# Two-layer adaLN network: attention, retention and an MLP in each layer

A Trainium2 kernel in Tile, and a series of changes to it. Each change is traced through the code, then its result is given.

Weights stream in the order of `PLAN`: `fill` loads pairs of pieces on the sync queue, and `pump` splits each piece that is not of an `ada` unit into a rounded high part and a remainder in at most `SLOTS` live pairs. `gemm` forms each product from three matmuls per k-tile, outside `attention` into a two-bank `pp` tile, and vector, scalar and gpsimd instructions evacuate and normalise. The modulation vectors land in `mod`, by units of the plan that run as closures in `self.later`, and for the late columns by the generator `ada_late`; `step` advances both between matrix products. Tile orders every read after the write that precedes it in the code, so a column of `mod` has to be written in the code before its reader. While `self.quiet` is set, `step` does nothing and `pump` starts no unit.

## The inputs

The reference program's inputs, by name, type and shape:

~~~text
x_prompt: float32 [1, 128, 1024]
x_sample: float32 [1, 512, 1024]
c: float32 [1, 1024]
cache_l0_attn_k: float32 [1, 128, 2, 64]
cache_l0_attn_v: float32 [1, 128, 2, 64]
cache_l0_swa_k: float32 [1, 128, 2, 64]
cache_l0_swa_v: float32 [1, 128, 2, 64]
state_l1_ret_fwd: float32 [1, 4, 256, 512]
state_l1_ret_bwd: float32 [1, 4, 256, 512]
c_ctx: float32 [1024]
l0_ada_w: float32 [1024, 6144]
l0_ada_b: float32 [6144]
l0_norm_mix: float32 [1024]
l0_norm_mlp: float32 [1024]
l0_w_in: float32 [1024, 1536]
l0_q_norm: float32 [64]
l0_k_norm: float32 [64]
l0_sink: float32 [8]
l0_w_out: float32 [1024, 1024]
l0_mlp_w1: float32 [1024, 4096]
l0_mlp_w2: float32 [4096, 1024]
l1_ada_w: float32 [1024, 6144]
l1_ada_b: float32 [6144]
l1_norm_mix: float32 [1024]
l1_norm_mlp: float32 [1024]
l1_w_in: float32 [1024, 6144]
l1_ret_decay_fwd: float32 [4]
l1_ret_decay_bwd: float32 [4]
l1_ret_gn: float32 [4, 512]
l1_w_out: float32 [2048, 1024]
l1_mlp_w1: float32 [1024, 4096]
l1_mlp_w2: float32 [4096, 1024]
final_norm: float32 [1024]
~~~

## The kernel

This version passes the check below. Parts that the changes do not touch are left out, as marked.

~~~python
from contextlib import ExitStack
import concourse.bass as bass
import concourse.tile as tile
from concourse import mybir
F32 = mybir.dt.float32
F32R = mybir.dt.float32r
ACTF = mybir.ActivationFunctionType
ALU = mybir.AluOpType
AX = mybir.AxisListType
P = 128
NT = 640
HALF = 320
KT = 8
SUB = 1024
SLOTS = 4
RAWS = 2
EPS = 1e-6
MASKED = -1e30
def columns(*widths):
    at, n = {}, 0
    for name, w in widths:
        at[name] = (n, n + w)
        n += w
    return at, n
VC, NVEC = columns(("cond", 16), ("nmix0", 16), ("nmlp0", 16), ("nmix1", 16), ("nmlp1", 16), ("nfin", 8),
                   ("adab", 192), ("gn", 16), ("qg", 1), ("kg", 1), ("sink", 8), ("dec", 8), ("pos", 2))
CC, NCON = columns(("ident", 128), ("blk", 128), ("perm", 128), ("cos", 512), ("sin", 512))
MC, NMASK = columns(("prev", 128), ("next", 128))
RC, NRC = columns(("row", 896), ("cosr", 8), ("sinr", 8), ("cosc", 64), ("sinc", 64))
def plan():
    out = []
    def ada(l, j, u):
        out.extend([("ada", l, j, u, 0), ("ada", l, j, u, 1)])
    for u in range(4):
        for j in (1, 0):
            ada(0, j, u)
    out += [("win0", n) for n in (4, 5, 10, 11, 0, 1, 2, 3, 6, 7, 8, 9)]
    for j in (2, 4, 3):
        for u in range(4):
            ada(0, j, u)
    out += [("wout0", r, n) for r in range(2) for n in range(4)]
    def mlp(l):
        m = [("w1", l, n) for n in range(8)]
        for c in range(4):
            if c < 3:
                m.append(("w1", l, 8 * (c + 1)))
                m += [("w2", l, c, n) for n in range(8)]
                m += [("w1", l, 8 * (c + 1) + n) for n in range(1, 8)]
            else:
                m += [("w2o", l, r, n) for r in (6, 7) for n in range(4)]
        return m
    out += mlp(0)
    q = [[("wq", h, 0), ("wq", h, 1), ("wk", h, 0), ("wk", h, 1)] for h in range(4)]
    for h in range(4):
        out += q[h] if h == 0 else q[h][1:]
        out += [("wv", h, s) for s in range(4)] + [("st", h, s) for s in range(2)]
        out += [("wg", h, n) for n in range(4)]
        if h < 3:
            out.append(q[h + 1][0])
        out += [("wout1", h, n) for n in range(4)]
    out += mlp(1)
    assert len(out) % 2 == 0
    for i, s in enumerate(out):
        if s[0] == "ada":
            assert i % 2 == s[4]
    return out
PLAN = plan()
LATE = [(0, 5, c) for c in range(2)] + [(1, j, c) for j in (1, 0, 2, 4, 3, 5) for c in range(2)]
class OView:
    def __init__(self, g, base):
        self.g, self.base = g, base
    def __getitem__(self, at):
        p, k, s = at
        return self.g[p, self.base + 2 * (k % 4) + k // 4, s]
class Prog:
    def __init__(self, ctx, tc, ins, outs):
        self.tc, self.nc, self.ins, self.outs = tc, tc.nc, ins, outs
        pool = lambda name, bufs, **k: ctx.enter_context(tc.tile_pool(name=name, bufs=bufs, **k))
        self.const = pool("const", 1)
        self.wraw = pool("wraw", RAWS)
        self.wsp = pool("wsp", SLOTS)
        self.tmp = pool("tmp", 4)
        self.nrm = pool("nrm", 1)
        self.small = pool("small", 4)
        self.raws = {}
        self.dma_at = 16
        self.pos = 16
        self.live = []
        self.first = 0
        self.taken = 0
        self.held = 0
        self.later = []
        self.room = True
        self.side = iter(())
        self.quiet = False
    def fill(self):
        while self.dma_at < len(PLAN) and self.dma_at < (self.pos // 2 + RAWS) * 2:
            t = self.wraw.tile([P, 2 * SUB], F32, tag="wr", name="wr")
            i = self.dma_at
            self.nc.sync.dma_start(
                out=t.rearrange("p (s n) -> p s n", s=2),
                in_=self.ins["w"][i:i + 2].rearrange("s p n -> p s n"),
            )
            self.raws[i // 2] = t
            self.dma_at += 2
    def pump(self, n=1, ada_pe=False):
        nc = self.nc
        while n > 0 and self.pos < len(PLAN):
            i = self.pos
            what = PLAN[i]
            raw = self.raws[i // 2]
            if what[0] == "ada":
                if self.later or self.quiet:
                    return
                (self.ada_pe if ada_pe else self.ada_dve)(raw, *what[1:4], self.unit_done)
                return
            else:
                if self.held >= SLOTS:
                    return
                r = raw[:, (i % 2) * SUB:(i % 2 + 1) * SUB]
                hi = self.wsp.tile([P, SUB], F32R, tag="wh", name="wh")
                lo = self.wsp.tile([P, SUB], F32R, tag="wl", name="wl")
                nc.scalar.copy(hi, r)
                nc.vector.tensor_tensor(lo, r, hi.bitcast(F32), ALU.subtract)
                self.live.append((what, hi, lo))
                self.held += 1
                self.pos += 1
            self.fill()
            n -= 1
    def unit_done(self):
        self.pos += 2
        self.fill()
    def take(self, *what):
        while not self.live:
            self.flush()
            self.pump()
        got, hi, lo = self.live.pop(0)
        assert got == what, (got, what)
        return hi, lo
    def done(self, n=1):
        self.held -= n
        self.room = True
        self.pump(2)
        self.step(2)
    def ada_out(self, ps, acc, l, j, u):
        nc = self.nc
        nc.scalar.copy(acc[:2, 0:256], ps[0:2, 0:256])
        def turn():
            for i in range(2):
                nc.tensor.transpose(ps[:, 256 + 2 * i:258 + 2 * i], acc[:2, 128 * i:128 * i + 128],
                                    self.ident[:2, :2])
            n = 8 * j + 2 * u
            b = VC["adab"][0] + 2 * (48 * l + n)
            nc.vector.tensor_tensor(
                self.mod[:, l, 2 * n:2 * n + 4], ps[:, 256:260], self.vec[:, b:b + 4], ALU.add
            )
        self.later.append(turn)
    def step(self, n=1):
        while n > 0 and not self.quiet:
            if self.later:
                self.later.pop(0)()
            elif self.room and next(self.side, None):
                self.room = False
            n -= 1
    def flush(self):
        assert not (self.later and self.quiet)
        while self.later:
            self.step()
    def ada_pe(self, raw, l, j, u, done):
        nc = self.nc
        acc = self.ada_tile.tile([P, 512], F32, tag="ada", name="acc")
        ps = self.ada_ps()
        def some(k):
            def go():
                for kt in (k, k + 1):
                    nc.tensor.matmul(
                        ps[0:2, 0:256], self.scond[:, 2 * kt:2 * kt + 2], raw[:, 256 * kt:256 * kt + 256],
                        start=kt == 0, stop=kt == KT - 1,
                    )
                if k == 6:
                    done()
                    self.ada_out(ps, acc, l, j, u)
            return go
        self.later += [some(k) for k in range(0, KT, 2)]
    def ada_dve(self, raw, l, j, u, done):
        nc = self.nc
        acc = self.ada_tile.tile([P, 512], F32, tag="ada", name="acc")
        def some(k):
            def go():
                for kt in (k, k + 1):
                    for c in range(2):
                        a = acc[:, 256 * c:256 * c + 256]
                        w = raw[:, 256 * kt:256 * kt + 256]
                        s = self.scond[:, 2 * kt + c:2 * kt + c + 1]
                        if kt == 0:
                            nc.vector.tensor_scalar(a, w, s, None, ALU.mult)
                        else:
                            nc.vector.scalar_tensor_tensor(a, w, s, a, ALU.mult, ALU.add)
                if k == 6:
                    done()
            return go
        def add():
            ps = self.ada_ps()
            for c in range(2):
                nc.tensor.matmul(
                    ps[0:2, 0:256], self.pick[:, 2 * c:2 * c + 2], acc[:, 256 * c:256 * c + 256],
                    start=c == 0, stop=c == 1,
                )
            self.ada_out(ps, acc, l, j, u)
        self.later += [some(k) for k in range(0, KT, 2)] + [add]
    def ada_late(self, mp):
        nc = self.nc
        raws = {}
        def load(i):
            if i < 2 * len(LATE):
                t = mp.tile([P, 2 * SUB], F32, tag="la", name="la", bufs=2)
                nc.sync.dma_start(out=t, in_=self.ins["wl"][i])
                raws[i] = t
        load(0)
        load(1)
        for i, (l, j, b) in enumerate(LATE):
            acc = mp.tile([P, 1024], F32, tag="lacc", name="acc")
            for k in range(KT):
                raw = raws[2 * i + k // 4]
                for c in range(2):
                    a = acc[:, 512 * c:512 * c + 512]
                    w = raw[:, 512 * (k % 4):512 * (k % 4) + 512]
                    s = self.scond[:, 2 * k + c:2 * k + c + 1]
                    if k == 0:
                        nc.vector.tensor_scalar(a, w, s, None, ALU.mult)
                    else:
                        nc.vector.scalar_tensor_tensor(a, w, s, a, ALU.mult, ALU.add)
                if k % 4 == 3:
                    load(2 * i + k // 4 + 2)
                yield
            hi = mp.tile([P, 1024], F32R, tag="lhi", name="lhi")
            lo = mp.tile([P, 1024], F32R, tag="llo", name="llo")
            self.split(hi, lo, acc)
            yield True
            ps = self.pp()
            for n, t in enumerate((hi, lo)):
                for c in range(2):
                    nc.tensor.matmul(ps[0:2, 0:512], self.pickr[:, 2 * c:2 * c + 2], t[:, 512 * c:512 * c + 512],
                                     start=n == 0 and c == 0, stop=n == 1 and c == 1)
            nc.scalar.copy(acc[:2, 0:512], ps[0:2, 0:512])
            yield True
            for c in range(4):
                nc.tensor.transpose(ps[:, 512 + 2 * c:514 + 2 * c], acc[:2, 128 * c:128 * c + 128],
                                    self.ident[:2, :2])
            n = 8 * j + 4 * b
            o = VC["adab"][0] + 2 * (48 * l + n)
            nc.vector.tensor_tensor(
                self.mod[:, l, 2 * n:2 * n + 8], ps[:, 512:520], self.vec[:, o:o + 8], ALU.add
            )
            yield
    def ada_ps(self):
        return self.pp()
    def pp(self):
        return self.ps["pp"].tile([P, 1024], F32, tag="pp", name="pp")
    def modc(self, l, j):
        return self.mod[:, l, 16 * j:16 * j + 16]
    def gain(self, l, j, name):
        a = self.gains[l, j]
        self.nc.vector.scalar_tensor_tensor(a, self.modc(l, j), 1.0, self.vcol(name), ALU.add, ALU.mult)
        return a
    def vcol(self, name):
        return self.vec[:, VC[name][0]:VC[name][1]]
    def acc_new(self):
        return self.nrm.tile([P, HALF], F32, tag="acc", name="acc")
    def sq_acc(self, acc, kt, half):
        nc = self.nc
        x = self.xT[:, kt, HALF * half:HALF * half + HALF]
        if kt == 0:
            nc.scalar.activation(acc, x, ACTF.Square)
        else:
            sq = self.tmp.tile([P, NT], F32, tag="t", name="sq")
            nc.scalar.activation(sq[:, :HALF], x, ACTF.Square)
            nc.gpsimd.tensor_tensor(acc, acc, sq[:, :HALF], ALU.add)
    def rsqrt(self, out, ps, v, scale=1.0):
        nc = self.nc
        nc.scalar.activation(v, ps, ACTF.Identity, bias=self.eps, scale=scale)
        nc.scalar.activation(out, v, ACTF.Abs_reciprocal_sqrt)
        nc.vector.tensor_tensor(v, v, out, ALU.mult)
        nc.vector.scalar_tensor_tensor(v, v, -0.5, out, ALU.mult, ALU.mult)
        nc.vector.scalar_tensor_tensor(out, v, 1.5, out, ALU.add, ALU.mult)
    def rstd(self, acc, ps):
        self.nc.tensor.matmul(ps, self.ones, acc, start=True, stop=True)
        v = self.tmp.tile([P, NT], F32, tag="t", name="v")
        r = self.nrm.tile([P, HALF], F32, tag="rstd", name="rstd")
        self.rsqrt(r, ps, v[:, :HALF])
        return r
    def pieces(self, half):
        return ((0, 128, 0), (128, HALF, 1)) if half == 0 else ((HALF, NT, 1),)
    def modulate(self, ha, a, b, r, half):
        nc = self.nc
        s = slice(HALF * half, HALF * half + HALF)
        last = None
        for kt in range(KT + 1):
            if kt < KT:
                t = self.tmp.tile([P, NT], F32, tag="t", name="t")[:, :HALF]
                nc.vector.tensor_tensor(t, self.xT[:, kt, s], r, ALU.mult)
                for p, e, c in self.pieces(half):
                    k = 2 * kt + c
                    u = t[:, p - s.start:e - s.start]
                    nc.scalar.activation(u, u, ACTF.Identity, bias=b[:, k:k + 1], scale=a[:, k:k + 1])
                nc.scalar.copy(ha[:, kt, s], t)
            if last is not None:
                nc.vector.tensor_tensor(ha[:, KT + kt - 1, s], last, ha[:, kt - 1, s].bitcast(F32), ALU.subtract)
            last = t
            yield
    def mm(self, out, wh, wl, rh, rl, start, stop):
        mm = self.nc.tensor.matmul
        n = range(len(out))
        for i in n:
            mm(out[i], wh, rh[i], start=start, stop=False)
        for i in n:
            mm(out[i], wh, rl[i], start=False, stop=False)
        for i in n:
            mm(out[i], wl, rh[i], start=False, stop=stop)
    def gemm(self, outs, halves, hi, lo, col, act, kts, ko, start=True, stop=True):
        for j, kt in enumerate(kts):
            c = col(j)
            sl = [slice(HALF * h, HALF * h + HALF) for h in halves]
            self.mm(
                outs, hi[:, c:c + P], lo[:, c:c + P], [act[:, kt, s] for s in sl], [act[:, ko + kt, s] for s in sl],
                start and j == 0, stop and j == len(kts) - 1,
            )
    def gemm_in(self, ps, hi, lo, ha, halves=(0, 1)):
        outs = [ps[:, 512 * h:512 * h + HALF] for h in halves]
        self.gemm(outs, halves, hi, lo, lambda j: P * j, ha, range(KT), KT)
    def both(self, ps):
        return ps.rearrange("p (b n) -> p b n", b=2)[:, :, :HALF]
    def two(self, t):
        return t.rearrange("p (b n) -> p b n", b=2)
    def residual(self, kt, half, ps, g):
        o = HALF * half
        for s, e, c in self.pieces(half):
            k = 2 * kt + c
            x = self.xT[:, kt, s:e]
            self.nc.vector.scalar_tensor_tensor(x, ps[:, s - o:e - o], g[:, k:k + 1], x, ALU.mult, ALU.add)
    def residual_both(self, kt, ps, g):
        for h in range(2):
            self.residual(kt, h, ps[:, 512 * h:512 * h + HALF], g)
    def last_piece(self, names, act, kts, ko, g, modulate):
        self.flush()
        self.quiet = True
        ws = []
        acc = mod = None
        for half in range(2):
            for i, name in enumerate(names):
                if half == 0:
                    ws.append(self.take(*name))
                hi, lo = ws[i]
                ps = self.pp()
                for m in range(2):
                    self.gemm([ps[:, 512 * m:512 * m + HALF]], [half], hi, lo,
                              lambda j: 256 * j + 128 * m, act, kts, ko)
                if half == 1:
                    if i == 0:
                        mod = modulate(self.rstd(acc, self.pp()[:, :HALF]), 0)
                    self.done()
                    for _ in range(2 if i < 3 else 9):
                        next(mod, None)
                if i == 0:
                    acc = self.acc_new()
                for m in range(2):
                    self.residual(2 * i + m, half, ps[:, 512 * m:512 * m + HALF], g)
                    self.sq_acc(acc, 2 * i + m, half)
        self.quiet = False
        return lambda room: modulate(self.rstd(acc, room), 1)
    def first_group(self, names, ha, second, epilogue):
        self.quiet = True
        w = [self.take(*n) for n in names]
# ... lines 374 to 384 left out
    def scope(self, name, side="right", bufs=1):
        s = ExitStack()
        p = s.enter_context(self.tc.tile_pool(name=name, bufs=bufs, side=side))
        return p, s.close
    def psums(self, name, **tags):
        s = ExitStack()
        return {t: s.enter_context(self.tc.tile_pool(name=name + t, bufs=b, space=bass.MemoryType.PSUM))
                for t, b in tags.items()}, s.close
    def run(self):
        with self.tc.manual_schedule():
            second = self.layer0(self.boot())
            second = self.mlp(0, second)
            second = self.retention(second)
            for _ in self.mlp(1, second)(self.pp()[:, :HALF]):
                pass
    def boot(self):
        nc, ins = self.nc, self.ins
        c = self.const
        self.vec = c.tile([P, NVEC], F32, name="vec")
        nc.sync.dma_start(out=self.vec, in_=ins["vec"])
        self.ident = c.tile([P, P], F32, name="ident")
        nc.sync.dma_start(out=self.ident, in_=ins["con"][:, 0:P])
        self.xT = c.tile([P, KT, NT], F32, name="xT")
        self.ones = c.tile([P, P], F32, name="ones")
        nc.vector.memset(self.ones, 1.0 / 1024)
        self.eps = c.tile([P, 1], F32, name="eps")
        nc.vector.memset(self.eps, EPS)
        self.pick = c.tile([P, 4], F32, name="pick")
        nc.vector.memset(self.pick, 0.0)
        nc.vector.memset(self.pick[:, 0:1], 1.0)
        nc.vector.memset(self.pick[:, 3:4], 1.0)
        self.pickr = c.tile([P, 4], F32R, name="pickr")
        nc.scalar.copy(self.pickr, self.pick)
        self.mod = c.tile([P, 2, 96], F32, name="mod")
        self.gains = {(l, j): c.tile([P, 16], F32, name=f"a{l}{j}") for l in range(2) for j in (1, 4)}
        self.scond = c.tile([P, 16], F32, name="scond")
        nc.scalar.activation(self.scond, self.vcol("cond"), ACTF.Silu)
        self.ps, self.close_ps = self.psums("pp0", pp=4)
        hp, self.close_ha = self.scope("ha0", side="left")
        ha = hp.tile([P, 16, NT], F32R, name="ha")
        bp, close = self.scope("boot", bufs=5)
        self.ada_tile = bp
        xn = bp.tile([P, KT, NT], F32, name="xn", bufs=1)
# ... lines 428 to 430 left out
        def load(i):
            t = bp.tile([P, 2 * SUB], F32, name="raw")
            nc.sync.dma_start(out=t.rearrange("p (s n) -> p s n", s=2),
                              in_=ins["w"][2 * i:2 * i + 2].rearrange("s p n -> p s n"))
            raw.append(t)
        for i in range(5):
            load(i)
        acc, r = (bp.tile([P, NT], F32, name=k, bufs=1) for k in ("acc", "r"))
        for kt in range(KT):
            sq = acc
            if kt:
                sq = self.tmp.tile([P, NT], F32, tag="t", name="sq")
# ... lines 443 to 449 left out
        def low(kt, t):
            nc.vector.tensor_tensor(ha[:, KT + kt], t, ha[:, kt].bitcast(F32), ALU.subtract)
        for i in range(8):
# ... lines 453 to 463 left out
            if i == 1:
# ... lines 465 to 468 left out
                v = self.tmp.tile([P, NT], F32, tag="t", name="v")
# ... lines 470 to 487 left out
    def layer0(self, ha):
        nc, ins = self.nc, self.ins
        kv, close_kv = self.scope("kv")
        self.con = kv.tile([P, NCON - P], F32, name="con")
        nc.gpsimd.dma_start(out=self.con, in_=ins["con"][:, P:NCON])
        self.kh = [kv.tile([P, 768], F32R, name=f"kh{i}") for i in range(4)]
        self.kl = [kv.tile([P, 768], F32R, name=f"kl{i}") for i in range(4)]
        self.v = kv.tile([P, 6, 4, 128], F32R, name="v")
        self.g = kv.tile([P, 16, NT], F32R, name="gq")
# ... lines 497 to 506 left out
        self.ha = hp.tile([P, 16, NT], F32R, name="ha")
# ... lines 508 to 513 left out
        return second
    def cons(self, name):
        a, b = CC[name]
        return self.con[:, a - P:b - P]
    def put_k(self, r, g, cols):
        nc = self.nc
        for i in range(2):
            own, other = slice(64 * i, 64 * i + 64), slice(64 - 64 * i, 128 - 64 * i)
            kh, kl = self.kh[2 * g + i], self.kl[2 * g + i]
            nc.scalar.copy(kh[own, cols], r[own])
            nc.scalar.copy(kh[other, cols], r[own])
            nc.vector.tensor_tensor(kl[own, cols], r[own], kh[own, cols].bitcast(F32), ALU.subtract)
            nc.vector.tensor_copy(kl[other, cols], kl[own, cols].bitcast(F32))
    def ctx_kv(self):
        nc = self.nc
        for g in range(2):
            k = self.tmp.tile([P, NT], F32, tag="t", name="kc")
            nc.gpsimd.dma_start(out=k[:, :128], in_=self.ins["kctx"][g])
            nc.gpsimd.dma_start(out=k[:, 128:256], in_=self.ins["vctx"][g])
            self.put_k(k[:, :128], g, slice(640, 768))
            vc = self.two(k[:, 128:256])
            vh = self.v[:, 5, 2 * g:2 * g + 2, 0:64]
            nc.scalar.copy(vh, vc)
            nc.vector.tensor_tensor(self.v[:, 5, 2 * g:2 * g + 2, 64:128], vc, vh.bitcast(F32), ALU.subtract)
    def head_norm(self, ps, gain):
        nc = self.nc
        r = self.tmp.tile([P, NT], F32, tag="t", name="r")
        y = self.tmp.tile([P, NT], F32, tag="t", name="y")
        nc.scalar.activation(self.two(r), self.both(ps), ACTF.Square)
        ms = self.pp()
        for h in range(2):
            nc.tensor.matmul(ms[:, 512 * h:512 * h + HALF], self.cons("blk"), r[:, HALF * h:HALF * h + HALF],
                             start=True, stop=True)
        self.rsqrt(self.two(y), self.both(ms), self.two(r))
        nc.vector.scalar_tensor_tensor(self.two(r), self.both(ps), gain, self.two(y), ALU.mult, ALU.mult)
        return r, y
    def rope(self, r, t):
        nc = self.nc
        sw = self.pp()
        x = r[:, 128:NT]
        nc.tensor.matmul(sw[:, :512], self.cons("perm"), x, start=True, stop=True)
        nc.vector.tensor_tensor(x, x, self.cons("cos"), ALU.mult)
        nc.vector.tensor_tensor(t[:, :512], sw[:, :512], self.cons("sin"), ALU.mult)
        nc.vector.tensor_tensor(x, x, t[:, :512], ALU.add)
    def in_proj0(self, ha):
        nc = self.nc
        pend = None
        for n in (4, 5, 10, 11, 0, 1, 2, 3, 6, 7, 8, 9):
            hi, lo = self.take("win0", n)
            ps = self.pp()
            self.gemm_in(ps, hi, lo, ha)
            if pend is not None:
                self.in_epilogue0(*pend)
            self.done()
            pend = (n, ps)
        self.in_epilogue0(*pend)
    def in_epilogue0(self, n, ps):
        nc = self.nc
        g = int(n >= 6)
        if n in (5, 11):
            r = self.tmp.tile([P, NT], F32, tag="t", name="r")
            nc.scalar.copy(self.two(r), self.both(ps))
            nc.gpsimd.dma_start(out=self.outs["v0"][g], in_=r[:, :128])
            vt = self.pp()
            for t in range(5):
                nc.tensor.transpose(vt[:, 128 * t:128 * t + 128], r[:, 128 * t:128 * t + 128], self.ident)
            s = vt[:, :640].rearrange("p (t n) -> p t n", t=5)
            for i in range(2):
                vh = self.v[:, 0:5, 2 * g + i, 0:64]
                src = s[:, :, 64 * i:64 * i + 64]
                nc.scalar.copy(vh, src)
                nc.vector.tensor_tensor(self.v[:, 0:5, 2 * g + i, 64:128], src, vh.bitcast(F32), ALU.subtract)
            return
        if g == 0:
            r, t = self.head_norm(ps, self.vcol("qg" if n < 4 else "kg"))
        else:
            r = self.tmp.tile([P, NT], F32, tag="t", name="r")
            t = self.tmp.tile([P, NT], F32, tag="t", name="t")
            nc.scalar.copy(self.two(r), self.both(ps))
        if n in (4, 10):
            nc.gpsimd.dma_start(out=self.outs["k0"][g], in_=r[:, :128])
        self.rope(r, t)
        if n in (4, 10):
            self.put_k(r, g, slice(0, 640))
            return
        s = 2 * (n if n < 4 else n - 2)
        nc.scalar.copy(self.g[0:64, s], r[0:64])
        nc.scalar.copy(self.g[64:128, s + 1], r[64:128])
        nc.vector.tensor_tensor(self.g[64:128, s], r[0:64], self.g[0:64, s].bitcast(F32), ALU.subtract)
        nc.vector.tensor_tensor(self.g[0:64, s + 1], r[64:128], self.g[64:128, s + 1].bitcast(F32), ALU.subtract)
    def smalls(self, *names):
        return [self.small.tile([P, 4], F32, tag=n, name=n) for n in names]
    def scores(self, out, h, q, keys, start=True, stop=True):
        g = h // 4
        nc = self.nc
        nc.tensor.matmul(out, self.g[:, h, q], self.kh[g][:, keys], start=start, stop=False)
        nc.tensor.matmul(out, self.g[:, h, q], self.kl[g][:, keys], start=False, stop=stop)
    def split(self, hi, lo, src):
        self.nc.scalar.copy(hi, src)
        self.nc.vector.tensor_tensor(lo, src, hi.bitcast(F32), ALU.subtract)
    def spans(self, h, t):
        if h < 8:
            return [(128, 512, 0), (640, 128, 512)]
        b0, b1 = max(t - 1, 0), min(t + 1, 3)
        n = 128 * (b1 - b0 + 1)
        if b1 == 3:
            return [(128 + 128 * b0, n + 128, 0)]
        return [(128 + 128 * b0, n, 0), (640, 128, n)]
    def qk(self, h, t):
        nc = self.nc
        s = self.ps["s"].tile([P, 1024], F32, tag="s", name="s")
# ... lines 625 to 640 left out
    def t_step(self, h, b, ts, ps):
        pt = self.ps["t"].tile([P, 512], F32, tag="t", name="pt")
        for j, t in enumerate(ts):
            if h < 8:
                c = 128 * b
            else:
                b0, b1 = max(t - 1, 0), min(t + 1, 3)
                c = 128 * (b1 - b0 + 1) if b == 4 else 128 * (b - b0)
            self.nc.tensor.transpose(pt[:, 128 * j:128 * j + 128], ps[t][:, c:c + 128], self.ident)
        return pt[:, :128 * len(ts)]
    def pv_step(self, pv, h, i, b, ts, hi, lo):
        nc = self.nc
        c = slice(128 * ts[0], 128 * ts[-1] + 128)
        w = self.v[:, 1 + b, h // 4, :]
        nc.tensor.matmul(pv[:, c], w, hi, start=i == 0, stop=False)
        nc.tensor.matmul(pv[:, c], w, lo, start=False, stop=i == 4)
    def o_step(self, pv, h, o):
        nc = self.nc
        u = self.tmp.tile([P, NT], F32, tag="t", name="u")
        nc.scalar.copy(u[0:64, :512], pv[64:128])
        p0 = 64 * (h % 2)
        nc.vector.tensor_tensor(o[p0:p0 + 64], pv[0:64], u[0:64, :512], ALU.add)
        if h % 2:
            f = h - 1
            self.split(self.g[:, f, 128:NT], self.g[:, f + 1, 128:NT], o)
    def blocks(self, h):
        every = [0, 1, 2, 3]
        return [(4, every)] + [(b, every if h < 8 else [t for t in every if abs(t - b) < 2]) for b in every]
    def timeline(self, fill):
# ... lines 670 to 674 left out
        def tile_at(tau):
            h, t = (tau + 1) // 5 + 1, (tau + 1) % 5
            return (h, t) if t < 4 and 0 <= h < n else None
        sc = {}
        for tau in range(-6, 5 * n + 2):
# ... lines 680 to 689 left out
            if before:
                h, t = before
                p = self.attp.tile([P, NT], F32, tag="p", name="p", bufs=8)
                s = sc.pop(before)
                p = p[:, :s.shape[1]]
                den[before] = self.small.tile([P, 1], F32, tag="den", name="den")
                nc.scalar.activation(p, s, ACTF.Exp, bias=neg[before], scale=0.125, accum_out=den[before])
                if h >= 8:
                    es[before] = self.small.tile([P, 1], F32, tag="es", name="es")
# ... lines 699 to 701 left out
            if cur:
                h, i = cur
                w = 128 * len(ts)
                hi = self.attp.tile([P, 512], F32R, tag="th", name="th", bufs=4)[:, :w]
                lo = self.attp.tile([P, 512], F32R, tag="tl", name="tl", bufs=4)[:, :w]
                nc.scalar.copy(hi, pt)
                turned[cur] = (*self.blocks(h)[i], hi, lo)
            if now:
                mx = self.small.tile([P, 1], F32, tag="mx", name="mx")
# ... lines 711 to 715 left out
            if now:
                h, t = now
                neg[now] = self.small.tile([P, 1], F32, tag="neg", name="neg")
# ... lines 719 to 732 left out
            if last:
                h, i = last
                if i == 0:
                    pvs[h] = self.ps["v"].tile([P, 512], F32, tag="v", name="pv")
                    if h % 2 == 0:
                        o = self.attp.tile([P, 512], F32, tag="o", name="o")
# ... lines 739 to 743 left out
    def prompt(self, g):
        nc = self.nc
        mx, neg, den, es = self.smalls("mx", "neg", "den", "es")
        s = self.ps["t"].tile([P, 512], F32, tag="t", name="s")
        p = self.tmp.tile([P, NT], F32, tag="t", name="p")
# ... lines 749 to 771 left out
        pt = self.ps["t"].tile([P, 512], F32, tag="t", name="pt")
# ... lines 773 to 775 left out
        hi = self.attp.tile([P, 512], F32R, tag="th", name="th", bufs=4)
        lo = self.attp.tile([P, 512], F32R, tag="tl", name="tl", bufs=4)
        self.split(hi, lo, pt)
        yield
        pv = self.ps["t"].tile([P, 512], F32, tag="t", name="pv")
        nc.tensor.matmul(pv, self.v[:, 0, g, :], hi, start=True, stop=False)
        nc.tensor.matmul(pv, self.v[:, 0, g, :], lo, start=False, stop=True)
        u = self.tmp.tile([P, NT], F32, tag="t", name="u")
        nc.scalar.copy(u[0:64, :512], pv[64:128])
        o = self.tmp.tile([P, NT], F32, tag="t", name="o")
# ... lines 786 to 794 left out
    def attention(self, ap):
        nc, ins = self.nc, self.ins
        self.attp = ap
        self.nsink = ap.tile([P, 8], F32, name="nsink")
        nc.vector.tensor_scalar(self.nsink, self.vcol("sink"), -1.0, None, ALU.mult)
        self.identr = ap.tile([P, P], F32R, name="identr")
        nc.scalar.copy(self.identr, self.ident)
        self.mask = ap.tile([P, NMASK], F32R, name="mask")
        m = self.tmp.tile([P, NT], F32, tag="t", name="m")
# ... lines 804 to 806 left out
        self.ada_ps = lambda: self.ps["t"].tile([P, 512], F32, tag="t", name="x")
        def ada(n):
            for _ in range(n):
                if PLAN[self.pos][0] != "ada":
                    return
                self.pump(1, ada_pe=True)
                while self.later:
                    self.step()
                    yield
        def out_piece():
# ... lines 817 to 819 left out
            for n in range(4):
                hi, lo = self.take("wout0", 0, n)
                for m in range(2):
                    for half in range(2):
                        x = self.ps["t"].tile([P, 512], F32, tag="t", name="x")
# ... lines 825 to 830 left out
        def wait(tau):
            while self.tau < tau:
                yield
        def fills():
            yield from self.prompt(0)
            yield from ada(8)
            yield from self.prompt(1)
            yield from ada(4)
            yield from wait(43)
            yield from out_piece()
            yield from self.prompt(2)
            yield from self.prompt(3)
        fill = fills()
        self.timeline(fill)
        for _ in fill:
            pass
        self.ada_ps = self.pp
    def mlp(self, l, second):
        nc = self.nc
        mp, close = self.scope(f"mlp{l}")
        g = mp.tile([P, 16, NT], F32R, name="g")
        g2 = self.modc(l, 5)
        if l == 0:
            self.side = self.ada_late(mp)
        def hidden(n, ps):
            r = mp.tile([P, NT], F32, tag="r", name="r", bufs=2)
            s = mp.tile([P, NT], F32, tag="s", name="s", bufs=2)
            self.step(2)
            nc.scalar.activation(self.two(r), self.both(ps), ACTF.Relu)
            nc.scalar.activation(s, r, ACTF.Square)
            self.split(g[:, n], g[:, KT + n], s)
        def w1(n):
            ps = self.pp()
            self.gemm_in(ps, *self.take("w1", l, n), self.ha)
            self.done()
            return ps
        self.first_group([("w1", l, n) for n in range(4)], self.ha, second, hidden)
        for n in range(4, 8):
            hidden(n, w1(n))
        for c in range(3):
            ahead = w1(8 * (c + 1))
            for n in range(8):
                ps = self.pp()
                self.gemm_in(ps, *self.take("w2", l, c, n), g)
                self.done()
                self.residual_both(n, ps, g2)
                self.step(2)
            hidden(0, ahead)
            self.step(2)
            for n in range(1, 8):
                hidden(n, w1(8 * (c + 1) + n))
        for n in range(4):
            hi, lo = self.take("w2o", l, 6, n)
            for m in range(2):
                ps = self.pp()
                self.gemm([ps[:, :HALF], ps[:, 512:512 + HALF]], (0, 1), hi, lo, lambda j: 256 * j + 128 * m,
                          g, range(4), KT)
                if m:
                    self.done()
                self.residual_both(2 * n + m, ps, g2)
        for _ in self.side:
            pass
        if l == 0:
            a, b = self.gain(1, 1, "nmix1"), self.modc(1, 0)
            then = lambda r, half: self.modulate(self.ha, a, b, r, half)
        else:
            then = self.final
        second = self.last_piece([("w2o", l, 7, n) for n in range(4)], g, range(4, 8), KT, g2, then)
        close()
        return second
# ... lines 901 to 910 left out
    def log_sigmoid(self, lg, t):
        nc = self.nc
        rp = self.rp
        e, z, q = (rp.tile([P, 8], F32, name=n) for n in ("lse", "lsz", "lsq"))
# ... lines 915 to 928 left out
    def retention(self, second):
# ... lines 930 to 932 left out
        self.rc = rp.tile([P, NRC], F32, name="rc")
        nc.gpsimd.dma_start(out=self.rc, in_=ins["rc"])
        self.qk = rp.tile([P, 8, NT], F32R, name="qk")
        self.rv = rp.tile([P, 5, 2, 512], F32R, name="rv")
        self.at = rp.tile([P, 4, 2, 512], F32R, name="at")
        self.atp = rp.tile([P, 2, 128], F32R, name="atp")
        self.o = rp.tile([P, 4, NT], F32, name="o")
        self.toep = rp.tile([P, 896], F32, name="toep")
        self.decf = rp.tile([P, 512], F32, name="decf")
        self.decb = rp.tile([P, 512], F32, name="decb")
        self.kp = rp.tile([P, 2, 128], F32, name="kp")
        self.lg = rp.tile([P, 8], F32, name="lg")
        self.wst = rp.tile([P, 8], F32, name="wst")
# ... lines 946 to 986 left out
    def rcon(self, name):
        a, b = RC[name]
        return self.rc[:, a:b]
    def qk_epilogue(self, i, ps):
        nc = self.nc
        r = self.tmp.tile([P, NT], F32, tag="t", name="r")
        sw = self.tmp.tile([P, NT], F32, tag="t", name="sw")
# ... lines 994 to 1010 left out
    def decays(self, h):
# ... lines 1012 to 1015 left out
        for c in (slice(0, 448), slice(448, 896)):
            t = self.toep[:, c]
            a = self.tmp.tile([P, NT], F32, tag="t", name="a")[:, :448]
# ... lines 1019 to 1060 left out
    def new_states(self, h):
        nc = self.nc
        for d in range(2):
# ... lines 1064 to 1068 left out
            for i in range(2):
                t = self.tmp.tile([P, NT], F32, tag="t", name="st")
                nc.scalar.copy(t[:, :512], ps[:, 512 * i:512 * i + 512])
                nc.gpsimd.dma_start(out=self.outs["st"][d, h, 128 * i:128 * i + 128], in_=t[:, :512])
    def ret_scores(self):
        nc = self.nc
        n = slice(128, NT)
        for jp in range(3):
            ps = self.pp()
            for jj in range(2):
# ... lines 1079 to 1088 left out
                t = self.tmp.tile([P, NT], F32, tag="t", name="att")
# ... lines 1090 to 1093 left out
    def ret_values(self, h):
# ... lines 1095 to 1098 left out
        ss = [self.nrm.tile([P, HALF], F32, tag=k, name="ss") for k in ("acc", "rstd")]
        for dv in range(4):
# ... lines 1101 to 1113 left out
            t1, t2 = (self.tmp.tile([P, NT], F32, tag="t", name=k) for k in ("t1", "t2"))
# ... lines 1115 to 1122 left out
            else:
                sq = self.tmp.tile([P, NT], F32, tag="t", name="sq")
# ... lines 1125 to 1128 left out
    def gate(self, h):
        nc = self.nc
        b = VC["gn"][0] + 4 * h
        for n in range(4):
# ... lines 1133 to 1135 left out
            if n == 0:
# ... lines 1137 to 1139 left out
                v, y = (self.tmp.tile([P, NT], F32, tag="t", name=k) for k in ("v", "y"))
# ... lines 1141 to 1145 left out
            sg = self.tmp.tile([P, NT], F32, tag="t", name="sg")
            nc.scalar.activation(self.two(sg), self.both(ps), ACTF.Silu)
            nc.vector.tensor_tensor(o, o, sg, ALU.mult)
            self.split(self.qk[:, n], self.qk[:, 4 + n], o)
def program(tc, ins, outs):
    with ExitStack() as ctx:
        p = Prog(ctx, tc, ins, outs)
        p.run()
        p.close_ps()
        p.close_ha()
def layout(a):
# ... lines 1157 to 1159 left out
    for s in PLAN:
# ... lines 1161 to 1177 left out
        elif k in ("wout0", "w2o", "wout1"):
            w, (r, n) = {"wout0": lambda: (a["l0_w_out"], s[1:]), "wout1": lambda: (a["l1_w_out"], s[1:]),
                         "w2o": lambda: (a[f"l{s[1]}_mlp_w2"], s[2:])}[k]()
            parts.append(w[512 * r:512 * r + 512, 256 * n:256 * n + 256].reshape(4, P, 256).transpose(1, 0, 2))
        elif k == "wv":
            w = a["l1_w_in"][256 * s[2]:256 * s[2] + 256, 2048 + 512 * s[1]:2560 + 512 * s[1]]
            parts.append(w.reshape(2, P, 512).transpose(1, 0, 2))
        elif k == "st":
            w = a["state_l1_ret_bwd" if s[2] else "state_l1_ret_fwd"][0, s[1]]
            parts.append(w.reshape(2, P, 512).transpose(1, 0, 2))
    w = np.stack([p.reshape(P, SUB) for p in parts])
    late = []
    for l, j, b in LATE:
        wa = a[f"l{l}_ada_w"][:, 1024 * j + 512 * b:1024 * j + 512 * b + 512]
        late += [wa[512 * k:512 * k + 512].reshape(4, P, 512).transpose(1, 0, 2).reshape(P, 2 * SUB) for k in range(2)]
    def cols(v):
        return np.asarray(v).reshape(-1, P).T
    vec = np.zeros((P, NVEC), f)
    def put(name, v):
        vec[:, VC[name][0]:VC[name][1]] = v
    put("cond", np.stack([cols(a["c_ctx"]), cols(a["c"][0])], 2).reshape(P, 16))
    for name, src in (("nmix0", "l0_norm_mix"), ("nmlp0", "l0_norm_mlp"), ("nmix1", "l1_norm_mix"),
                      ("nmlp1", "l1_norm_mlp")):
# ... lines 1201 to 1204 left out
    put("qg", np.tile(a["l0_q_norm"], 2)[:, None])
    put("kg", np.tile(a["l0_k_norm"], 2)[:, None])
    put("sink", np.tile(a["l0_sink"][None], (P, 1)))
    put("dec", np.tile(np.concatenate([a["l1_ret_decay_fwd"], a["l1_ret_decay_bwd"]])[None], (P, 1)))
# ... lines 1209 to 1227 left out
    for name, n in (("r", 8), ("c", 64)):
        ang = (np.arange(n, dtype=f)[None] * inv).astype(f)
        rc[:, RC["cos" + name][0]:RC["cos" + name][1]] = np.cos(ang)
        rc[:, RC["sin" + name][0]:RC["sin" + name][1]] = np.sin(ang) * sign
    x = np.concatenate([a["x_prompt"][0], a["x_sample"][0]]).T.reshape(KT, P, NT).transpose(1, 0, 2)
    kctx = np.stack([a[f"cache_l0_{n}_k"][0].transpose(1, 2, 0).reshape(P, P) for n in ("attn", "swa")])
    vctx = np.stack([a[f"cache_l0_{n}_v"][0].reshape(P, P) for n in ("attn", "swa")])
    ins = {"w": w, "wl": np.stack(late), "vec": vec, "con": con, "mask": mask, "rc": rc, "x": x, "kctx": kctx, "vctx": vctx}
    return {k: np.ascontiguousarray(v) for k, v in ins.items()}
OUTS = {"y": (P, KT, NT), "k0": (2, P, P), "v0": (2, P, P), "st": (2, 4, 256, 512)}
def kernel(**inputs):
    import numpy as np
    import concourse.bacc as bacc
    from concourse.bass_utils import run_bass_kernel_spmd
    arrays = layout({k: np.asarray(v) for k, v in inputs.items()})
    nc = bacc.Bacc("TRN2", target_bir_lowering=False, num_devices=1)
    ins = {k: nc.dram_tensor(f"in_{k}", v.shape, mybir.dt.from_np(v.dtype), kind="ExternalInput").ap()
           for k, v in arrays.items()}
    outs = {k: nc.dram_tensor(f"out_{k}", s, F32, kind="ExternalOutput").ap() for k, s in OUTS.items()}
    with tile.TileContext(nc) as tc:
        program(tc, ins, outs)
    r = run_bass_kernel_spmd(nc, [{f"in_{k}": v for k, v in arrays.items()}], core_ids=[0]).results[0]
    y = r["out_y"].transpose(2, 1, 0).reshape(NT, 1024)
    k0, v0, st = r["out_k0"], r["out_v0"], r["out_st"]
    back = lambda t: np.ascontiguousarray(t.reshape(2, 64, 128).transpose(2, 0, 1))[None]
    return (np.ascontiguousarray(y[:128])[None], np.ascontiguousarray(y[128:])[None], back(k0[0]), back(v0[0]),
            back(k0[1]), back(v0[1]), np.ascontiguousarray(st[0])[None], np.ascontiguousarray(st[1])[None])
~~~

## The check

Each version is built for the chip and then run in the instruction-level simulator with its race detector on. The run must end, and the outputs must be finite and agree with the reference within bounds. A version can fail by a data race (a PSUM bank conflict among them), a semaphore race, a deadlock, NaN or inf, wrong values, a read of memory that it has not written, or a refusal by the build. The simulator fills memory that was never written with NaN and refuses most reads of bytes that still belong to an earlier tile. Tile gives a tile its slot at its first write; tiles of one tag take their slots in the order in which the code first writes them, while other ready work may be reordered; a deadlock over slots is found when the kernel is built.

## Change 1, to the kernel above

~~~diff
--- before.py
+++ after.py
@@ -855,7 +855,7 @@
         def hidden(n, ps):
             r = mp.tile([P, NT], F32, tag="r", name="r", bufs=2)
             s = mp.tile([P, NT], F32, tag="s", name="s", bufs=2)
-            self.step(2)
+            self.step(1)
             nc.scalar.activation(self.two(r), self.both(ps), ACTF.Relu)
             nc.scalar.activation(s, r, ACTF.Square)
             self.split(g[:, n], g[:, KT + n], s)
@@ -874,7 +874,7 @@
                 self.gemm_in(ps, *self.take("w2", l, c, n), g)
                 self.done()
                 self.residual_both(n, ps, g2)
-                self.step(2)
+                self.step(1)
             hidden(0, ahead)
             self.step(2)
             for n in range(1, 8):
~~~

The step counts in `hidden` and after `residual_both` in the `w2` loop of `mlp` drop from two to one, so `self.later` and `ada_late` are advanced less often. Two things are to be checked: whether `ada_late` writes each `(0, 5)` column of `mod` before `residual_both` reads it through `g2`, and whether draining `self.side` before `gain` finds a free `pp` slot for every remaining block.

`ada_late` yields 11 times per block, and the eleventh advance writes `mod`. The ninth and tenth return True, which clears `self.room` until the next `done`. `PLAN` has no `ada` entry from `mlp(0)` on, so every step goes to the generator. Nothing between `first_group` and the residuals changes `quiet`, and the passing kernel fills these columns only through `step`, so `quiet` is false there.

Counting from zero after `first_group`, `w1` and `hidden` for 4, 5 and 6 make advances 1 to 9. `w1(7)` makes the tenth, and `w1(8)` makes 11 and 12, so columns 0 to 7 precede `residual_both(0, ...)`. The `w2` rounds make 13 to 15, 16 to 18, 19 and 20, then 21. In round 4 `done` makes the 22nd, just ahead of the first read of columns 8 and 9. Advances inside `first_group` could only bring this forward.

The drain ignores `room`. Each block's matmuls, copy, transposes and add precede the next block's `pp` write, and every `ps` of the MLP already has its `hidden` or `residual_both`. Each slot is freed by earlier code, and blocks 2 to 13 precede `gain`.

Verdict: it passes the check.

Result: the version passed the check.

## Change 2, on top of change 1

~~~diff
--- before.py
+++ after.py
@@ -850,8 +850,6 @@
         mp, close = self.scope(f"mlp{l}")
         g = mp.tile([P, 16, NT], F32R, name="g")
         g2 = self.modc(l, 5)
-        if l == 0:
-            self.side = self.ada_late(mp)
         def hidden(n, ps):
             r = mp.tile([P, NT], F32, tag="r", name="r", bufs=2)
             s = mp.tile([P, NT], F32, tag="s", name="s", bufs=2)
~~~

`mlp` no longer assigns `self.ada_late(mp)` to `self.side` for layer 0, so `self.side` keeps the empty iterator from the constructor. Two things are to be checked: whether the `(0, 5)` columns of `mod` are written before `residual_both` reads them through `g2`, and whether the layer 1 columns of `mod` are written before `gain` and `modc` use them.

`g2 = self.modc(l, 5)` is `mod[:, 0, 80:96]` in layer 0. The printed writers of `mod` are `turn` in `ada_out`, which serves the `ada` units of `PLAN`, and the add at the end of each block of `ada_late`, which serves `LATE`. For layer 0 the plan holds `j` of 1, 0, 2, 4 and 3, four units each; the pair `(0, 5)` stands only in `LATE`. With `self.side = iter(())`, `next(self.side, None)` returns None on every step, so no block of `LATE` is ever computed.

After `hidden` for 0 to 7 and `ahead = w1(8)`, the first round of the `w2` loop calls `residual_both(0, ps, g2)`. Its `scalar_tensor_tensor` takes `g[:, 0:1]`, column 80 of `mod`, which has no write before it. That read fails the check, and on a chip it would scale the residual by stale bytes.

The layer 1 columns are a second fault: `for _ in self.side` runs zero times and `gain(1, 1, "nmix1")` reads them unwritten. It stands behind 32 calls of `residual_both` in the code, and either read alone fails the check.

Verdict: it reads memory that it has not written, or goes out of bounds.

Result: the version read memory that it had not written, or went out of bounds.

~~~text
RuntimeError: Attempt to read data for sbuf tensor mod_90 (id: 13) accessed memory that's uninitialized
~~~

## Change 3, on top of change 1

~~~diff
--- before.py
+++ after.py
@@ -90,7 +90,6 @@
         self.taken = 0
         self.held = 0
         self.later = []
-        self.room = True
         self.side = iter(())
         self.quiet = False
     def fill(self):
@@ -139,7 +138,6 @@
         return hi, lo
     def done(self, n=1):
         self.held -= n
-        self.room = True
         self.pump(2)
         self.step(2)
     def ada_out(self, ps, acc, l, j, u):
@@ -156,11 +154,8 @@
             )
         self.later.append(turn)
     def step(self, n=1):
-        while n > 0 and not self.quiet:
-            if self.later:
-                self.later.pop(0)()
-            elif self.room and next(self.side, None):
-                self.room = False
+        while n > 0 and self.later and not self.quiet:
+            self.later.pop(0)()
             n -= 1
     def flush(self):
         assert not (self.later and self.quiet)
@@ -236,14 +231,14 @@
             hi = mp.tile([P, 1024], F32R, tag="lhi", name="lhi")
             lo = mp.tile([P, 1024], F32R, tag="llo", name="llo")
             self.split(hi, lo, acc)
-            yield True
+            yield
             ps = self.pp()
             for n, t in enumerate((hi, lo)):
                 for c in range(2):
                     nc.tensor.matmul(ps[0:2, 0:512], self.pickr[:, 2 * c:2 * c + 2], t[:, 512 * c:512 * c + 512],
                                      start=n == 0 and c == 0, stop=n == 1 and c == 1)
             nc.scalar.copy(acc[:2, 0:512], ps[0:2, 0:512])
-            yield True
+            yield
             for c in range(4):
                 nc.tensor.transpose(ps[:, 512 + 2 * c:514 + 2 * c], acc[:2, 128 * c:128 * c + 128],
                                     self.ident[:2, :2])
~~~

The `room` flag is removed, `step` now runs only entries of `self.later`, and the `yield True` statements in `ada_late` become plain yields. Two things are to be checked: whether `ada_late` is advanced far enough to write the `(0, 5)` columns of `mod` before `residual_both` reads `g2`, and whether the drain of `self.side` writes the layer 1 columns before `gain` reads them.

`self.side = self.ada_late(mp)` only creates the generator; none of its body runs until the first advance. `step` now loops on `self.later` alone, so neither `done` nor the steps in `hidden` and the `w2` loop reach it. The one remaining line that advances it is `for _ in self.side:`, behind the `w2o` row 6 loop.

Before that line `mlp` calls `residual_both` 24 times in the three `w2` rounds and 8 times for row 6. The very first, with `c` and `n` both 0, reads `g[:, 0:1]` of `g2`, which is column 80 of `mod` in layer 0. `PLAN` has `ada` units for `j` of 1, 0, 2, 4 and 3 only; `(0, 5)` belongs to `LATE`. The write of that column stands later in the code than the read, so Tile makes the write wait for the read, not the reverse. The residual takes memory that was never written; on a chip it would be scaled by stale bytes.

The second place holds: the drain runs all 14 blocks, 12 of them for layer 1, ahead of `self.gain(1, 1, "nmix1")`. The failure comes before it.

Verdict: it reads memory that it has not written, or goes out of bounds.

Result: the version read memory that it had not written, or went out of bounds.

~~~text
RuntimeError: Attempt to read data for sbuf tensor mod_90 (id: 13) accessed memory that's uninitialized
~~~

## Change 4, to the kernel above

~~~diff
--- before.py
+++ after.py
@@ -325,9 +325,14 @@
                 outs, hi[:, c:c + P], lo[:, c:c + P], [act[:, kt, s] for s in sl], [act[:, ko + kt, s] for s in sl],
                 start and j == 0, stop and j == len(kts) - 1,
             )
-    def gemm_in(self, ps, hi, lo, ha, halves=(0, 1)):
+    def gemm_in(self, ps, hi, lo, ha, halves=(0, 1), mid=None):
         outs = [ps[:, 512 * h:512 * h + HALF] for h in halves]
-        self.gemm(outs, halves, hi, lo, lambda j: P * j, ha, range(KT), KT)
+        cut = KT // 2 if mid else KT
+        self.gemm(outs, halves, hi, lo, lambda j: P * j, ha, range(cut), KT, stop=cut == KT)
+        if mid:
+            mid()
+            self.gemm(outs, halves, hi[:, SUB // 2:], lo[:, SUB // 2:], lambda j: P * j, ha, range(cut, KT), KT,
+                      start=False)
     def both(self, ps):
         return ps.rearrange("p (b n) -> p b n", b=2)[:, :, :HALF]
     def two(self, t):
@@ -535,45 +540,29 @@
             vh = self.v[:, 5, 2 * g:2 * g + 2, 0:64]
             nc.scalar.copy(vh, vc)
             nc.vector.tensor_tensor(self.v[:, 5, 2 * g:2 * g + 2, 64:128], vc, vh.bitcast(F32), ALU.subtract)
-    def head_norm(self, ps, gain):
-        nc = self.nc
-        r = self.tmp.tile([P, NT], F32, tag="t", name="r")
-        y = self.tmp.tile([P, NT], F32, tag="t", name="y")
-        nc.scalar.activation(self.two(r), self.both(ps), ACTF.Square)
-        ms = self.pp()
-        for h in range(2):
-            nc.tensor.matmul(ms[:, 512 * h:512 * h + HALF], self.cons("blk"), r[:, HALF * h:HALF * h + HALF],
-                             start=True, stop=True)
-        self.rsqrt(self.two(y), self.both(ms), self.two(r))
-        nc.vector.scalar_tensor_tensor(self.two(r), self.both(ps), gain, self.two(y), ALU.mult, ALU.mult)
-        return r, y
-    def rope(self, r, t):
-        nc = self.nc
-        sw = self.pp()
-        x = r[:, 128:NT]
-        nc.tensor.matmul(sw[:, :512], self.cons("perm"), x, start=True, stop=True)
-        nc.vector.tensor_tensor(x, x, self.cons("cos"), ALU.mult)
-        nc.vector.tensor_tensor(t[:, :512], sw[:, :512], self.cons("sin"), ALU.mult)
-        nc.vector.tensor_tensor(x, x, t[:, :512], ALU.add)
     def in_proj0(self, ha):
-        nc = self.nc
-        pend = None
+        gens = []
         for n in (4, 5, 10, 11, 0, 1, 2, 3, 6, 7, 8, 9):
             hi, lo = self.take("win0", n)
             ps = self.pp()
-            self.gemm_in(ps, hi, lo, ha)
-            if pend is not None:
-                self.in_epilogue0(*pend)
+            self.gemm_in(ps, hi, lo, ha, mid=lambda: self.turn_over(gens))
             self.done()
-            pend = (n, ps)
-        self.in_epilogue0(*pend)
+            gens.append(self.in_epilogue0(n, ps))
+            next(gens[-1])
+        while gens:
+            self.turn_over(gens)
+    def turn_over(self, gens):
+        for g in list(gens):
+            if next(g, 0) == 0:
+                gens.remove(g)
     def in_epilogue0(self, n, ps):
         nc = self.nc
         g = int(n >= 6)
+        r = self.tmp.tile([P, NT], F32, tag="t", name="r")
         if n in (5, 11):
-            r = self.tmp.tile([P, NT], F32, tag="t", name="r")
             nc.scalar.copy(self.two(r), self.both(ps))
             nc.gpsimd.dma_start(out=self.outs["v0"][g], in_=r[:, :128])
+            yield 1
             vt = self.pp()
             for t in range(5):
                 nc.tensor.transpose(vt[:, 128 * t:128 * t + 128], r[:, 128 * t:128 * t + 128], self.ident)
@@ -584,15 +573,28 @@
                 nc.scalar.copy(vh, src)
                 nc.vector.tensor_tensor(self.v[:, 0:5, 2 * g + i, 64:128], src, vh.bitcast(F32), ALU.subtract)
             return
+        t = self.tmp.tile([P, NT], F32, tag="t", name="t")
         if g == 0:
-            r, t = self.head_norm(ps, self.vcol("qg" if n < 4 else "kg"))
+            nc.scalar.activation(self.two(r), self.both(ps), ACTF.Square)
+            yield 1
+            ms = self.pp()
+            for h in range(2):
+                nc.tensor.matmul(ms[:, 512 * h:512 * h + HALF], self.cons("blk"), r[:, HALF * h:HALF * h + HALF],
+                                 start=True, stop=True)
+            self.rsqrt(self.two(t), self.both(ms), self.two(r))
+            gain = self.vcol("qg" if n < 4 else "kg")
+            nc.vector.scalar_tensor_tensor(self.two(r), self.both(ps), gain, self.two(t), ALU.mult, ALU.mult)
         else:
-            r = self.tmp.tile([P, NT], F32, tag="t", name="r")
-            t = self.tmp.tile([P, NT], F32, tag="t", name="t")
             nc.scalar.copy(self.two(r), self.both(ps))
         if n in (4, 10):
             nc.gpsimd.dma_start(out=self.outs["k0"][g], in_=r[:, :128])
-        self.rope(r, t)
+        yield 1
+        sw = self.pp()
+        x = r[:, 128:NT]
+        nc.tensor.matmul(sw[:, :512], self.cons("perm"), x, start=True, stop=True)
+        nc.vector.tensor_tensor(x, x, self.cons("cos"), ALU.mult)
+        nc.vector.tensor_tensor(t[:, :512], sw[:, :512], self.cons("sin"), ALU.mult)
+        nc.vector.tensor_tensor(x, x, t[:, :512], ALU.add)
         if n in (4, 10):
             self.put_k(r, g, slice(0, 640))
             return
~~~

`in_epilogue0` becomes a staged generator with `head_norm` and `rope` inlined, and `in_proj0` advances pending generators through `mid`, halfway through each `gemm_in`. Two things are to be checked: whether the `pp` and `tmp` tiles of overlapping epilogues always find a free slot, and whether the second `gemm` call continues the sum in `ps` with the matching halves of `hi` and `lo`.

A `g == 0` epilogue other than that of `n` 5 has three stages, the others two. In the middle of a product, `turn_over` advances the older generator first. Unfinished `pp` tiles are then the current `ps`, the predecessor's `ps` until its second stage, and one of `ms`, `sw` or `vt`: three, against `pp=4`. An `add` and its `turn` run inside one `done`, with only the current `ps` open. In `tmp`, `r` takes its slot in the first stage and `t` only when `rsqrt` or the sine product writes it. The older epilogue finishes with its `r` and `t` before the predecessor writes `t`; the new `r` is the third of four slots. `while gens` completes the last epilogue.

With `mid`, `cut` is 4. The first call starts each bank once and passes `stop=False`; the second passes `start=False`. `hi[:, SUB // 2:]` starts at column 512, so index `j` addresses 512 + 128`j`, which is 128`kt` for `kt` 4 to 7, and `lo` likewise.

Matmuls issued in between use other `pp` tiles, each two whole banks. The Trainium skill's page "PSUM — Partial Sum Buffer" confines a start's clearing to its own 2 KiB bank, so the partial sum stays.

Verdict: it passes the check.

Result: the version passed the check.
